# A change to a kernel

A Trainium2 kernel in Tile. Each change is traced through the code before it is run; then its result is given, and at the end why.

## The inputs

From the reference program:

~~~python
D_MODEL = 1024
BATCH = 1
SEQ = 256
DEPTH = 2
CHUNK = 64
QBLK = 128
A_HEADS = 4
A_DQK = 64
A_DV = 2 * A_DQK
B_HEADS = 4
B_DH = 128
C_HEADS = 4
C_DK = 128
C_DV = 256
ROPE_BASE = 10000.0
N_BRANCH = 3
D_FF = 2816
CONV_W = 3
LN_EPS = 1e-5
ALPHA = (2 * DEPTH) ** 0.25
BETA = (8 * DEPTH) ** -0.25
SPLITS = (A_HEADS * 2 * A_DQK, A_HEADS * 2 * A_DQK, A_HEADS * A_DV,
          B_HEADS * B_DH, B_HEADS * B_DH, B_HEADS * B_DH, B_HEADS,
          C_HEADS * C_DK, C_HEADS * C_DK, C_HEADS * C_DV, C_HEADS * C_DV,
          N_BRANCH * D_MODEL)
D_IN = int(sum(SPLITS))
SPLIT_IDX = tuple(int(v) for v in np.cumsum(SPLITS)[:-1])
N_MIXERS = 2
N_EVEN = (DEPTH + 1) // 2
N_ODD = DEPTH // 2
ALPHA_2 = (2.0 * DEPTH) ** 0.25
BETA_INIT = (8.0 * DEPTH) ** -0.25
GDN_K_HEADS = 4
GDN_V_HEADS = 8
GDN_HEAD_K = 128
GDN_HEAD_V = 128
GDN_KDIM = GDN_K_HEADS * GDN_HEAD_K
GDN_VDIM = GDN_V_HEADS * GDN_HEAD_V
GDN_CONV = 4
GDN_CHUNK = 64
GDN_QKV = 2 * GDN_KDIM + GDN_VDIM
def setup_inputs(seed=0):
    out = dict(first_inputs(seed))
    for name, value in second_inputs(seed + 1).items():
        if name != "x":
            out[name + "_2"] = value
    return out
def setup_inputs(seed=0):
    import zlib
    import numpy as np
    out = dict(_drawn_inputs(seed))
    spreads = {}
    factors = {'b_in': 4.112,
     'lam_q1': 43.81,
     'lam_k1': 5.207,
     'lam_q2': 8.0,
     'lam_k2': 5.32,
     'g_diff': 8.0,
     'g_ret': 8.0,
     'b_conv': 8.0,
     'a_norm_w_2': 18.332,
     'b_b_in_2': 5.057,
     'b_sinks_2': 8.0,
     'rel_bias_2': 3.052}
    for name, (base, spread) in spreads.items():
        noise = np.random.default_rng([zlib.crc32(name.encode()), seed]).standard_normal(out[name].shape)
        drawn = base * np.exp(spread * noise) if base else spread * noise
        out[name] = __import__('jax').numpy.asarray(drawn.astype(out[name].dtype))
    for name, factor in factors.items():
        out[name] = (out[name] * factor).astype(out[name].dtype)
    return out
~~~

## The kernel

This version passes the check below. Parts that the changes do not touch are left out, as marked.

~~~python
import math
from contextlib import ExitStack
import numpy as np
import concourse.bass as bass
from concourse import mybir
from concourse.masks import make_identity
F32 = mybir.dt.float32
F32R = mybir.dt.float32r
U32 = mybir.dt.uint32
I32 = mybir.dt.int32
AF = mybir.ActivationFunctionType
ALU = mybir.AluOpType
AX = mybir.AxisListType
PSUM = bass.MemoryType.PSUM
ALPHA = 4.0 ** 0.25
EPS = 1e-5
CAP = 128
class K:
    def __init__(self, ctx, tc, nraw=5, nhl=2, nunit=18):
        self.nunit = nunit
        self.tc, self.nc = tc, tc.nc
        self.xp = ctx.enter_context(tc.tile_pool(name="xp", bufs=1))
        self.dram = ctx.enter_context(tc.tile_pool(name="dram", bufs=1, space=bass.MemoryType.DRAM))
# ... lines 24 to 29 stand in the diff
        self.ps = ctx.enter_context(tc.tile_pool(name="ps", bufs=1, space=PSUM))
        nc = self.nc
        self.ident = self.const.tile([128, 128], F32, name="ident")
        make_identity(nc, self.ident)
        self.ones = self.const.tile([128, 128], F32, name="ones")
        nc.vector.memset(self.ones, 1.0)
        self.nhalf = self.const.tile([128, 8], F32, name="nhalf")
        nc.vector.memset(self.nhalf, -0.5)
    def scope(self, ctx, nunit, nraw=0, nhl=0):
        tc = self.tc
        self.nunit = nunit
        self.raws, self.hls = self.raws[:1], self.hls[:1]
        if nraw:
            self.raws.append((ctx.enter_context(tc.tile_pool(name="raw2", bufs=nraw)), nraw))
        if nhl:
            self.hls.append((ctx.enter_context(tc.tile_pool(name="hl2", bufs=nhl)), nhl))
        self.act = ctx.enter_context(tc.tile_pool(name="act", bufs=1))
        self.sm = ctx.enter_context(tc.tile_pool(name="sm", bufs=2))
    def tick(self, n=1):
# ... lines 49 to 54 stand in the diff
        for p, b, *tags in pools:
            if n < b:
                return p, tags
            n -= b
    def unit(self, shape, name, dt=F32):
        n = int(np.prod(shape[1:]))
        t = self.act.tile([128, 1024], dt, tag="u", name=name, bufs=self.nunit)
        if len(shape) == 2:
            return t[:, :n]
        v = t[:, :n]
        if len(shape) == 3:
            return v.rearrange("p (a b) -> p a b", a=shape[1])
        return v.rearrange("p (a b c) -> p a b c", a=shape[1], b=shape[2])
    def xT(self):
        r = []
        for g in ("xh", "xl"):
            v = self.xp.tile([128, 2048], F32R, tag=g, name=g, bufs=1).rearrange("p (k n) -> p k n", k=8)
            r.append([v[:, 0:4, :], v[:, 4:8, :]])
        return tuple(r)
    def load(self, src, k, n):
        t = self.rotate(self.raws, self.nraw)[0].tile([128, 2048], F32, tag="raw", name="raw")
        self.nraw += 1
        v = t[:, : k * n].rearrange("p (k n) -> p k n", k=k)
        self.nc.sync.dma_start(v, src)
        return v
    def split(self, raw, k, n):
        pool, tags = self.rotate(self.hls, self.nhl)
        self.nhl += 1
        th, tl = tags or ("wh", "wl")
        h = pool.tile([128, 2048], F32R, tag=th, name="wh")
        l = pool.tile([128, 2048], F32R, tag=tl, name="wl")
# ... lines 86 to 92 stand in the diff
        self.nc.vector.tensor_tensor(lo, src, hi.bitcast(F32), op=ALU.subtract)
    def mm3(self, ps, xh, xl, wh, wl, start, stop):
# ... lines 95 to 101 stand in the diff
            n = min(4, nk - k0)
            pt = self.ps.tile([128, 4, 128], F32, tag="ms", name="pt", bufs=3)
            for j in range(n):
                nc.tensor.transpose(pt[:, j, :], x[:, (k0 + j) * 128:(k0 + j + 1) * 128], self.ident)
            if hi is not None:
                self.hilo(hi[k0 // 4][:, :n, t * 128:(t + 1) * 128], lo[k0 // 4][:, :n, t * 128:(t + 1) * 128], pt[:, :n, :])
            if f32 is not None:
                nc.scalar.activation(f32[k0 // 4][:, :n, t * 128:(t + 1) * 128], pt[:, :n, :], AF.Copy)
    def ln_stats(self, r):
        nc = self.nc
        st = self.sm.tile([128, 2, 6], F32, tag="st", name="st")
        for j in range(2):
            nc.vector.bn_stats(st[:, j, :], r[:, j * 512:(j + 1) * 512])
        mv = self.sm.tile([128, 2], F32, tag="mv", name="mv")
        nc.vector.bn_aggr(mv, st.rearrange("p a b -> p (a b)"))
        rs = self.sm.tile([128, 1], F32, tag="rs", name="rs")
        nc.vector.tensor_scalar_add(rs, mv[:, 1:2], EPS)
        nc.gpsimd.tensor_tensor(rs, rs, self.nhalf[:, :1], op=ALU.pow)
        return mv, rs
    def affine_T(self, x, t, A, B, hi=None, lo=None, f32=None):
        nc = self.nc
        for k0 in (0, 4):
            pt = self.ps.tile([128, 4, 128], F32, tag="ms", name="pt", bufs=3)
            for j in range(4):
                nc.tensor.transpose(pt[:, j, :], x[:, (k0 + j) * 128:(k0 + j + 1) * 128], self.ident)
            ts = slice(t * 128, (t + 1) * 128)
            if f32 is not None:
                h = f32[k0 // 4][:, :, ts]
            else:
                h = self.act.tile([128, 4, 128], F32, tag="tmp", name="hT", bufs=4)
            for j in range(4):
                k = k0 + j
                if j % 2:
                    nc.scalar.activation(h[:, j, :], pt[:, j, :], AF.Identity, bias=B[:, k:k + 1], scale=A[:, k:k + 1])
                else:
                    nc.vector.tensor_scalar(h[:, j, :], pt[:, j, :], A[:, k:k + 1], B[:, k:k + 1], op0=ALU.mult, op1=ALU.add)
            if hi is not None:
                self.hilo(hi[k0 // 4][:, :, ts], lo[k0 // 4][:, :, ts], h)
    def normalize(self, rt):
        nc = self.nc
        mv, rs = self.ln_stats(rt)
        nc.vector.tensor_scalar(rt, rt, mv[:, 0:1], rs, op0=ALU.subtract, op1=ALU.mult)
    def scale_rows(self, rt, g, b):
        self.nc.vector.tensor_tensor(rt, rt, g, op=ALU.mult)
        self.nc.vector.tensor_tensor(rt, rt, b, op=ALU.add)
SQB = 128 ** -0.5
def gemm_tok(s, xh, xl, w, nk, evac, chunks, rows=None, last_split=0):
    nc = s.nc
    for ci, c in enumerate(chunks):
        ps = [s.ps.tile([128, 512], F32, tag="mm", name="gm", bufs=3) for _ in range(2)]
# ... lines 152 to 159 left out
        def mms(t, k0, n, wh, wl):
            for k in range(n):
                kk = k0 + k
                s.mm3(ps[t], xh[kk // 4][:, kk % 4, t * 128:(t + 1) * 128], xl[kk // 4][:, kk % 4, t * 128:(t + 1) * 128],
                      wh[:, k, :], wl[:, k, :], start=(kk == 0), stop=(kk == nk - 1))
        for k0, n in main:
            r = s.load(wsrc[:, k0:k0 + n, :], n, 512)
            wh, wl = s.split(r, n, 512)
            for t in range(2):
                mms(t, k0, n, wh, wl)
# ... lines 170 to 178 left out
def gemm_T(s, xh, xl, wsrc, evac, ncol=256):
    nc = s.nc
    r = s.load(wsrc, 8, ncol)
    wh, wl = s.split(r, 8, ncol)
    ps = s.ps.tile([128, 2, 256], F32, tag="mm", name="gt", bufs=3)
    for b in range((ncol + 127) // 128):
        w = min(128, ncol - b * 128)
        o = ps[:w, b, :]
        for k in range(8):
            a = wh[:, k, b * 128:b * 128 + w]
# ... lines 189 to 193 left out
class Block1:
    def __init__(self, s, a):
        self.s, self.a = s, a
        nc = s.nc
        A = s.act
        self.cst = A.tile([128, CW], F32, tag="cst", name="cst")
# ... lines 200 to 211 left out
        self.cT = A.tile([128, 8], F32, tag="cT", name="cT")
        craw = A.tile([128, 8], F32, tag="craw", name="craw")
        nc.gpsimd.dma_start(craw, a["cT"])
        nc.scalar.activation(self.cT, craw, AF.Silu)
        self.onesr = A.tile([128, 128], F32R, tag="onesr", name="onesr")
        nc.vector.tensor_copy(self.onesr, s.ones)
        self.bada = []
        for l in range(2):
            t = A.tile([128, 48], F32, tag="bada%d" % l, name="bada")
            nc.gpsimd.dma_start(t, a["b_adaT"][l])
            self.bada.append(t)
        self.lnc = A.tile([128, 2, 2, 2, 8], F32, tag="lnc", name="lnc")
        nc.gpsimd.dma_start(self.lnc, a["lnc"])
        self.rowi = A.tile([1, 128], F32R, tag="rowi", name="rowi")
        self.keyi = A.tile([1, 64], F32R, tag="keyi", name="keyi")
# ... lines 227 to 234 left out
    def brow(self, src):
        t = self.s.act.tile([128, 512], F32, tag="brow", name="brow", bufs=2)
        self.s.nc.gpsimd.dma_start(t, src.to_broadcast([128, 512]))
# ... lines 238 to 251 left out
    def ada_split(self, acc):
# ... lines 253 to 255 left out
        nc.gpsimd.tensor_tensor(t[:, 1, :], acc, t[:, 0, :].bitcast(F32), op=ALU.subtract)
# ... lines 257 to 290 left out
    def background(self, tasks):
# ... lines 292 to 297 left out
        self.s.bg.extend(q)
    def col(self, name):
        return self.s.sm.tile([128, 8], F32, tag="col", name=name, bufs=12)
    def lncols(self, l, i):
        return self.lnc[:, l, i, 0, :], self.lnc[:, l, i, 1, :]
    def lnrows(self, l, i):
# ... lines 304 to 306 left out
        s.nc.gpsimd.dma_start(g, a["ln_g"][l, i:i + 1, :].to_broadcast([128, 1024]))
        s.nc.gpsimd.dma_start(b, a["ln_b"][l, i:i + 1, :].to_broadcast([128, 1024]))
        return g, b
    def fuse(self, l, i, sc1, sh):
        nc = self.s.nc
        g, b = self.lncols(l, i)
        A, B = self.col("A"), self.col("B")
        nc.vector.tensor_tensor(B, b, sc1, op=ALU.mult)
        nc.vector.tensor_tensor(B, B, sh, op=ALU.add)
        nc.vector.tensor_tensor(A, g, sc1, op=ALU.mult)
        return A, B
    def lam(self, l):
# ... lines 319 to 321 left out
        nc.gpsimd.dma_start(v, a["lam"][l:l + 1, :].to_broadcast([128, 256]))
# ... lines 323 to 326 left out
        nc.vector.reduce_sum(e, pr, axis=AX.X)
        nc.scalar.activation(e, e, AF.Exp)
        nl = s.sm.tile([128, 1], F32, tag="nlam", name="nlam", bufs=1)
        nc.vector.scalar_tensor_tensor(nl, e[:, 1:2], -lam_init, e[:, 0:1], op0=ALU.add, op1=ALU.subtract)
        return nl
    def mixer(self, l, xh, xl):
        s, nc, a = self.s, self.s.nc, self.a
        A = s.act
# ... lines 335 to 340 left out
        gd = A.tile([128, 512], F32, tag="gd", name="gd")
        nc.gpsimd.dma_start(gd, a["g_diff"][l:l + 1, :].to_broadcast([128, 512]))
# ... lines 343 to 367 left out
        gemm_tok(s, xh, xl, wN, 8, evv(av), [0], rows=bN)
# ... lines 369 to 372 left out
        gemm_tok(s, xh, xl, wN, 8, evv(bv), [1], rows=bN)
# ... lines 374 to 379 left out
        gemm_tok(s, xh, xl, wN, 8, self.ev_rot(cT), [2, 3], rows=bN)
# ... lines 381 to 383 left out
        gemm_tok(s, xh, xl, wN, 8, ev_cv, [4, 5], rows=bN)
# ... lines 385 to 395 left out
        gemm_tok(s, xh, xl, wN, 8, ev_cg, [6, 7], rows=bN)
# ... lines 397 to 415 left out
    def merge(self, l, br, xh, xl, yh, yl, m, wN, bN, sig=None):
# ... lines 417 to 419 left out
        for h in range(2):
            sg = sig[h] if sig is not None else self.gate(l, br, h, xh, xl, wN, bN)
            def ev(c, t, ps, b):
# ... lines 423 to 425 left out
                else:
                    tmp = s.act.tile([128, 512], F32, tag="tmp", name="mtmp", bufs=4)
                    nc.vector.tensor_tensor(tmp, ps, sg[:, t, :], op=ALU.mult)
                    nc.vector.tensor_tensor(mv, mv, tmp, op=ALU.add)
# ... lines 430 to 437 left out
    def attn_a(self, aT, av, nl, gd):
# ... lines 439 to 441 left out
        for t in range(2):
            kw = 128 * (t + 1)
            po = s.ps.tile([128, 4, 128], F32, tag="ms", name="po", bufs=3)
            for hp in range(2):
                p, sm = [], []
                for m in range(2):
# ... lines 448 to 454 left out
                    nc.vector.reduce_max(mx, S[:, :, :kw], axis=AX.X)
                    nc.vector.tensor_scalar(mx, mx, -sc, None, op0=ALU.mult)
                    pm = s.act.tile([128, 2, 256], F32, tag="tmp", name="pa", bufs=4)
# ... lines 458 to 469 left out
            o = s.act.tile([128, 4, 128], F32, tag="tmp", name="oa", bufs=4)
# ... lines 471 to 488 left out
    def forget(self, l, xh, xl):
# ... lines 490 to 492 left out
        wh = s.sm.tile([128, 8, 4], F32R, tag="wbfh", name="wbfh", bufs=1)
        wl = s.sm.tile([128, 8, 4], F32R, tag="wbfl", name="wbfl", bufs=1)
        s.hilo(wh, wl, w)
        b = s.sm.tile([4, 1], F32, tag="bbf", name="bbf", bufs=1)
        nc.gpsimd.dma_start(b, a["b_bf"][l])
        z = small_T(s, xh, xl, wh, wl, 4, b)
# ... lines 499 to 504 left out
        nc.vector.scalar_tensor_tensor(logf, z, 0.0, nax, op0=ALU.min, op1=ALU.subtract)
# ... lines 506 to 517 left out
    def attn_b(self, bqk, bv, nlf, Fq):
        s, nc = self.s, self.s.nc
        y = (lambda u: [u[:, 0, :], u[:, 1, :]])(s.unit([128, 2, 512], "yb"))
        for t in range(2):
            kw = 128 * (t + 1)
            po = s.ps.tile([128, 4, 128], F32, tag="ms", name="po", bufs=3)
            for h in range(4):
# ... lines 525 to 529 left out
                p = s.act.tile([128, 256], F32, tag="tmp", name="pb", bufs=4)
                nc.vector.scalar_tensor_tensor(p[:, :kw], S[:, :kw], Fq[:, t, h:h + 1], self.maskB[:, 256 - kw:], op0=ALU.add, op1=ALU.add)
                mx = s.sm.tile([128, 1], F32, tag="mxb", name="mxb")
                nc.vector.reduce_max(mx, p[:, :kw], axis=AX.X)
# ... lines 534 to 540 left out
    def ev_rot(self, cT):
        s, nc = self.s, self.s.nc
        def ev(c, t, ps, b):
            z = s.act.tile([128, 4, 2, 64], F32, tag="tmp", name="zr", bufs=4)
# ... lines 545 to 547 left out
            cb = self.cos[:, t, None, :].to_broadcast([128, 4, 64])
            sb = self.sin[:, t, None, :].to_broadcast([128, 4, 64])
# ... lines 550 to 554 left out
            nc.vector.tensor_tensor(r[:, :, 0, :], r[:, :, 0, :], u[:, :, 0, :], op=ALU.subtract)
# ... lines 556 to 562 left out
    def attn_c(self, cT, cv, gs):
        s, nc = self.s, self.s.nc
        y = [s.unit([128, 1024], "yc") for _ in range(2)]
        for h in range(4):
# ... lines 567 to 569 left out
            P = s.act.tile([128, 384], F32, tag="tmp", name="Pc", bufs=4)
# ... lines 571 to 582 left out
            rs = s.sm.tile([128, 2], F32, tag="rsc", name="rsc")
            nc.vector.tensor_scalar_add(rs, mv[:, :, 1], EPS)
            nc.gpsimd.tensor_tensor(rs, rs, s.nhalf[:, :2], op=ALU.pow)
            for t in range(2):
                yv = y[t][:, hs]
                nc.vector.tensor_scalar(yv, po[:, t, :], mv[:, t, 0:1], rs[:, t:t + 1], op0=ALU.subtract, op1=ALU.mult)
                nc.vector.tensor_tensor(yv, yv, gs[t][:, hs], op=ALU.mult)
        return y
    def ffn(self, l, xh, xl):
        s, nc, a = self.s, self.s.nc, self.a
        wc = s.sm.tile([128, 22, 4], F32, tag="wc", name="wc", bufs=1)
        nc.gpsimd.dma_start(wc, a["conv"][l])
        hh = [s.unit([128, 4, 256], "hTh", F32R) for _ in range(6)]
        hl = [s.unit([128, 4, 256], "hTl", F32R) for _ in range(6)]
        for i in range(11):
            pu = []
            gemm_T(s, xh, xl, a["w_up"][l, i], pu.append)
            gemm_T(s, xh, xl, a["w_up"][l, 11 + i], pu.append)
            u, g = pu
            cv = s.act.tile([128, 2, 256], F32, tag="tmp", name="cvu", bufs=4)
            for b in range(2):
                j = 2 * i + b
                nc.scalar.activation(cv[:, b, :], u[:, b, :], AF.Identity, bias=wc[:, j, 3:4], scale=wc[:, j, 2:3])
                for q in (1, 0):
                    d = 2 - q
                    nc.vector.scalar_tensor_tensor(cv[:, b, d:], u[:, b, :256 - d], wc[:, j, q:q + 1], cv[:, b, d:], op0=ALU.mult, op1=ALU.add)
            ge = s.act.tile([128, 2, 256], F32, tag="tmp", name="geu", bufs=4)
            nc.scalar.activation(ge, cv, AF.Gelu)
            nc.vector.tensor_tensor(ge, ge, g, op=ALU.mult)
            j = 2 * (i % 2)
            s.hilo(hh[i // 2][:, j:j + 2, :], hl[i // 2][:, j:j + 2, :], ge)
        return hh, hl
    def resid(self, l, i, xh, xl, w, nk, x, gt, A, B):
        s, nc = self.s, self.s.nc
        g, b = self.lnrows(l, i)
        hh, hl = s.xT()
        def ev(c, t, ps, _):
            cs = slice(c * 512, (c + 1) * 512)
            tmp = s.act.tile([128, 512], F32, tag="tmp", name="rtmp", bufs=4)
            nc.vector.tensor_tensor(tmp, ps, gt[:, cs], op=ALU.mult)
            nc.vector.scalar_tensor_tensor(x[:, t, cs], x[:, t, cs], ALPHA, tmp, op0=ALU.mult, op1=ALU.add)
            if c == 1:
# ... lines 625 to 632 stand in the diff
        xh, xl = s.xT()
        xT = [s.unit([128, 4, 256], "xT0") for _ in range(2)]
        for t in range(2):
            s.transpose_tok(x[:, t, :], t, f32=xT)
        sc, sh = self.col("sc"), self.col("sh")
        for h in range(2):
            for j, d in ((1, sc), (0, sh)):
                self.ada_col(0, j, h, self.ada_acc(0, j, h), d)
            hs = xT[h]
            for k in range(4):
                kk = h * 4 + k
                if k % 2:
                    nc.scalar.activation(hs[:, k, :], hs[:, k, :], AF.Identity, bias=sh[:, kk:kk + 1], scale=sc[:, kk:kk + 1])
                else:
                    nc.vector.tensor_scalar(hs[:, k, :], hs[:, k, :], sc[:, kk:kk + 1], sh[:, kk:kk + 1], op0=ALU.mult, op1=ALU.add)
            for q in range(2):
                qs = slice(2 * q, 2 * q + 2)
                s.hilo(xh[h][:, qs, :], xl[h][:, qs, :], hs[:, qs, :])
        for l in range(2):
            sc2, sh2 = self.col("sc2"), self.col("sh2")
            gt1, gt2 = s.unit([128, 1024], "gt1"), s.unit([128, 1024], "gt2")
            self.background(self.ada_tasks(l, 4, sc2) + self.ada_tasks(l, 3, sh2) + self.ada_tasks(l, 2, gt1))
            mh, ml = self.mixer(l, xh, xl)
            s.tick(len(s.bg))
            A, B = self.fuse(l, 0, sc2, sh2)
            xh, xl = self.resid(l, 0, mh, ml, lambda c: a["w_out"][l, c], 8, x, gt1, A, B)
            tasks = self.ada_tasks(l, 5, gt2)
            if l == 0:
                sc1, sh1 = self.col("sc1"), self.col("sh1")
                tasks += self.ada_tasks(1, 1, sc1) + self.ada_tasks(1, 0, sh1)
            self.background(tasks)
            fh, fl = self.ffn(l, xh, xl)
            s.tick(len(s.bg))
            A, B = self.fuse(l, 1, sc1, sh1) if l == 0 else nxt
            xh, xl = self.resid(l, 1, fh, fl, lambda c: a["w_down"][l, c], 22, x, gt2, A, B)
        return xh, xl
def small_T(s, xh, xl, wh, wl, n, bias):
    nc = s.nc
    ps = s.ps.tile([128, 256], F32, tag="ms", name="zT", bufs=3)
    o = ps[:n, :]
    for k in range(8):
        nc.tensor.matmul(o, wh[:, k, :], xh[k // 4][:, k % 4, :], start=(k == 0), stop=False)
        nc.tensor.matmul(o, wh[:, k, :], xl[k // 4][:, k % 4, :], start=False, stop=False)
# ... lines 676 to 688 left out
def consts():
# ... lines 690 to 693 left out
    D = []
    for h in range(4):
        g = 1.0 - 2.0 ** (-5.0 - h)
        d = k[None] - i[:, None]
        D.append(np.where(d >= 0, np.exp(np.log(g) * np.maximum(d, 0)), 0.0) * 128 ** -0.5)
    D = np.stack(D, 1).reshape(128, 1024).astype(np.float32)
# ... lines 700 to 703 left out
    return np.ascontiguousarray(np.concatenate([tri, mb, D, cs, sn], 1))
# ... lines 705 to 707 left out
GEPS = 1e-6
SQ = 128 ** -0.5
NEG = -1e30
class Block2:
    def __init__(self, s, a):
        self.s, self.a = s, a
        nc = s.nc
        c = s.act.tile([128, CW2], F32, tag="cst", name="cst2")
        nc.gpsimd.dma_start(c, a["cst2"])
        o = 0
        def take(n):
            nonlocal o
            v = c[:, o:o + n]
            o += n
            return v
        self.triblk = take(128)
        self.blk1 = take(128)
        self.half = [take(128), take(128)]
        self.tri64 = take(64)
        self.maskT = take(64)
        self.maskL = take(64)
        self.e4 = take(16).rearrange("p (h m) -> p h m", h=4)
    def lnrows(self, i, j):
        s, a = self.s, self.a
        g = s.unit([128, 1024], "lng")
        b = s.unit([128, 1024], "lnb")
        s.nc.gpsimd.dma_start(g, a["ln_g2"][i, j:j + 1, :].to_broadcast([128, 1024]))
        s.nc.gpsimd.dma_start(b, a["ln_b2"][i, j:j + 1, :].to_broadcast([128, 1024]))
        return g, b
    def resid(self, i, j, xh, xl, w, nk, x, transposed=True):
        s, nc = self.s, self.s.nc
        g, b = self.lnrows(i, j)
        A, B = s.lnc2[:, i, j, 0, :], s.lnc2[:, i, j, 1, :]
        T = s.xT() if transposed else None
        xT = None if transposed else [s.unit([128, 4, 256], "xTf") for _ in range(2)]
        def ev(c, t, ps, _):
            xv = x[:, t, c * 512:(c + 1) * 512]
            nc.vector.scalar_tensor_tensor(xv, xv, ALPHA, ps, op0=ALU.mult, op1=ALU.add)
            if c == 1:
                s.normalize(x[:, t, :])
                if transposed:
                    s.affine_T(x[:, t, :], t, A, B, *T)
# ... lines 750 to 758 stand in the diff
        nc.gpsimd.dma_start(wc, a["gdn_conv"])
        normw = s.sm.tile([128, 128], F32, tag="normw", name="normw", bufs=1)
        nc.gpsimd.dma_start(normw, a["gdn_norm"].to_broadcast([128, 128]))
        kT = s.unit([128, 4, 256], "kT")
        qT = s.unit([128, 4, 256], "qT")
        vb = [s.unit([128, 8, 128], "vb") for _ in range(2)]
        def conv(i, dst):
            def ev(u):
                cv = s.act.tile([128, 2, 256], F32, tag="tmp", name="cvg", bufs=4)
                for b in range(2):
                    j = 2 * i + b
                    nc.scalar.activation(cv[:, b, :], u[:, b, :], AF.Copy, scale=wc[:, j, 3:4])
                    for q in (2, 1, 0):
                        d = 3 - q
                        nc.vector.scalar_tensor_tensor(cv[:, b, d:], u[:, b, :256 - d], wc[:, j, q:q + 1], cv[:, b, d:], op0=ALU.mult, op1=ALU.add)
                if dst is not None:
                    j = 2 * (i % 2)
                    nc.scalar.activation(dst[:, j:j + 2, :], cv, AF.Silu)
                    return
                nc.scalar.activation(cv, cv, AF.Silu)
                h0 = 2 * (i - 4)
                pt = s.ps.tile([128, 2, 2, 128], F32, tag="ms", name="ptv", bufs=3)
                for t in range(2):
                    for b in range(2):
                        nc.tensor.transpose(pt[:, t, b, :], cv[:, b, t * 128:(t + 1) * 128], s.ident)
                for t in range(2):
                    nc.vector.tensor_tensor(vb[t][:, h0:h0 + 2, :], pt[:, t], bvs[:, t, h0:h0 + 2, None].to_broadcast([128, 2, 128]), op=ALU.mult)
            return ev
        def norms(src):
            pn = s.ps.tile([128, 256], F32, tag="ms", name="pn", bufs=3)
            for u in range(2):
                sq = s.act.tile([128, 2, 256], F32, tag="tmp", name="sqg", bufs=4)
                nc.scalar.activation(sq, src[:, 2 * u:2 * u + 2, :], AF.Square)
                for b in range(2):
                    h = 2 * u + b
                    nc.tensor.matmul(pn[:4, :], self.e4[:, h, :], sq[:, b, :], start=(h == 0), stop=(h == 3))
            sn = s.sm.tile([4, 256], F32, tag="zsT", name="nrm", bufs=1)
            nc.scalar.activation(sn, pn[:4, :], AF.Copy)
            pt = s.ps.tile([128, 2, 4], F32, tag="ms", name="nt", bufs=3)
            for t in range(2):
                nc.tensor.transpose(pt[:, t, :], sn[:, t * 128:(t + 1) * 128], s.ident[:4, :4])
            r = s.sm.tile([128, 2, 4], F32, tag="ssq", name="ssq")
            nc.vector.tensor_scalar_add(r, pt, GEPS)
            return r
        def rep2(v):
            return v[:, :, :, None].to_broadcast([128, 2, 4, 2])
# ... lines 805 to 823 left out
        A = s.unit([128, 2, 8, 64], "A")
        QT = s.unit([128, 2, 8, 64], "QT")
        for t in range(2):
            d = s.act.tile([128, 8, 64], F32, tag="tmp", name="dg", bufs=4)
            nc.vector.tensor_tensor(d, pf[t], gcum[:, t, :, None].to_broadcast([128, 8, 64]), op=ALU.subtract)
            nc.vector.scalar_tensor_tensor(A[:, t], d, -1.0, self.maskL[:, None, :].to_broadcast([128, 8, 64]), op0=ALU.mult, op1=ALU.add)
            nc.vector.tensor_tensor(QT[:, t], d, self.maskT[:, None, :].to_broadcast([128, 8, 64]), op=ALU.add)
            nc.scalar.activation(A[:, t], A[:, t], AF.Exp)
            nc.scalar.activation(QT[:, t], QT[:, t], AF.Exp)
        def inner(rhs, t, name):
            pk_ = s.ps.tile([128, 4, 64], F32, tag="ms", name=name, bufs=3)
            for p in range(2):
                tk = slice(t * 128 + p * 64, t * 128 + p * 64 + 64)
                for kh in range(4):
                    nc.tensor.matmul(pk_[p * 64:(p + 1) * 64, kh], kT[:, kh, tk], rhs[:, kh, tk], start=True, stop=True)
            return pk_[:, :, None, :].to_broadcast([128, 4, 2, 64])
        def v4(u):
            return u.rearrange("p (k r) i -> p k r i", r=2)
        for t in range(2):
            pk_ = inner(kT, t, "pkk")
            nc.vector.tensor_tensor(v4(A[:, t]), v4(A[:, t]), pk_, op=ALU.mult)
            nc.vector.tensor_tensor(A[:, t], A[:, t], b2[:, t, :, None].to_broadcast([128, 8, 64]), op=ALU.mult)
        D = self.inverse_diag(A)
        nkb = [s.unit([128, 8, 128], "nkb") for _ in range(2)]
        kd = [s.unit([128, 8, 128], "kd") for _ in range(2)]
        for t in range(2):
            pt = s.ps.tile([128, 4, 128], F32, tag="ms", name="ptk", bufs=3)
            for kh in range(4):
                nc.tensor.transpose(pt[:, kh, :], kT[:, kh, t * 128:(t + 1) * 128], s.ident)
            pb = pt[:, :, None, :].to_broadcast([128, 4, 2, 128])
            for dst, sc in ((nkb[t], nbe), (kd[t], egl)):
                sv = sc[:, t].rearrange("p (k r) -> p k r", r=2)[:, :, :, None].to_broadcast([128, 4, 2, 128])
                nc.vector.tensor_tensor(dst.rearrange("p (k r) d -> p k r d", r=2), sv, pb, op=ALU.mult)
        for i in (0, 1):
            gemm_T(s, xh, xl, a["gdn_in_T"][i], conv(i, qT))
        sq_ = norms(qT)
        rq = rsqrt(sq_)
        fq = s.sm.tile([128, 2, 8], F32, tag="fq", name="fq", bufs=1)
        nc.vector.tensor_scalar(h2(fq), rep2(rq), SQ, None, op0=ALU.mult)
        for t in range(2):
            pk_ = inner(qT, t, "pqk")
            nc.vector.tensor_tensor(v4(QT[:, t]), v4(QT[:, t]), pk_, op=ALU.mult)
        for i in range(4, 8):
            gemm_T(s, xh, xl, a["gdn_in_T"][i], conv(i, None))
        zs = [s.unit([128, 1024], "zs") for _ in range(2)]
        def ev_z(c, t, ps, _):
            v = zs[t][:, c * 512:(c + 1) * 512]
            nc.scalar.activation(v, ps, AF.Silu)
# ... lines 872 to 878 stand in the diff
                r = slice(p * 64, (p + 1) * 64)
                pw = s.ps.tile([128, 8, 64], F32, tag="dn", name="pw", bufs=2)
                for h in range(8):
                    nc.tensor.matmul(pw[:, h, :], nkb[t][r, h, :], U[r, t, h, :], start=True, stop=True)
                nc.scalar.activation(nw[t][:, p], pw, AF.Copy)
        st = None
        o = [s.unit([128, 8, 128], "og") for _ in range(2)]
        for c in range(4):
            t, p = c // 2, c % 2
            r = slice(p * 64, (p + 1) * 64)
            tk = slice(c * 64, c * 64 + 64)
            if p == 0:
                vn = s.unit([128, 8, 128], "vn")
            if c < 3:
                sn = s.unit([128, 8, 128], "st")
            for g in range(2):
                pv = s.ps.tile([128, 4, 128], F32, tag="dn", name="pvn", bufs=2)
                for q in range(4):
                    h = g * 4 + q
                    ov = pv[r, q, :]
                    nc.tensor.matmul(ov, U[r, t, h, :], vb[t][r, h, :], start=True, stop=(c == 0))
                    if c > 0:
                        nc.tensor.matmul(ov, nw[t][:, p, h, :], st[:, h, :], start=False, stop=True)
                nc.scalar.activation(vn[r, g * 4:(g + 1) * 4, :], pv[r], AF.Copy)
            if c < 3:
                for g in range(2):
                    pst = s.ps.tile([128, 4, 128], F32, tag="ms", name="pst", bufs=3)
                    for q in range(4):
                        h = g * 4 + q
                        nc.tensor.matmul(pst[:, q, :], kd[t][r, h, :], vn[r, h, :], start=True, stop=True)
                        if c > 0:
                            nc.vector.scalar_tensor_tensor(sn[:, h, :], st[:, h, :], dl[:, c, h:h + 1], pst[:, q, :], op0=ALU.mult, op1=ALU.add)
                    if c == 0:
                        nc.scalar.activation(sn[:, g * 4:(g + 1) * 4, :], pst, AF.Copy)
            for g in range(2):
                if c > 0:
                    p1 = s.ps.tile([128, 4, 128], F32, tag="mm", name="po1", bufs=3)
                    for q in range(2):
                        kh = g * 2 + q
                        nc.tensor.matmul(p1[r, 2 * q:2 * q + 2, :], qT[:, kh, tk], st[:, 2 * kh:2 * kh + 2, :], start=True, stop=True)
                p2 = s.ps.tile([128, 4, 128], F32, tag="mm", name="po2", bufs=3)
                for q in range(4):
# ... lines 921 to 925 left out
                else:
                    nc.vector.tensor_tensor(ov, p1[r], eg[r, t, g * 4:(g + 1) * 4, None].to_broadcast([64, 4, 128]), op=ALU.mult)
# ... lines 928 to 948 left out
    def gates(self, xh, xl):
# ... lines 950 to 952 left out
        wh = s.sm.tile([128, 8, 16], F32R, tag="wbah", name="wbah", bufs=1)
        wl = s.sm.tile([128, 8, 16], F32R, tag="wbal", name="wbal", bufs=1)
        s.hilo(wh, wl, w)
        z = small_T(s, xh, xl, wh, wl, 16, None)
        par = s.sm.tile([128, 2, 8], F32, tag="par", name="par", bufs=1)
        nc.gpsimd.dma_start(par[:, 0, :], a["gdn_alog"].to_broadcast([128, 8]))
        nc.gpsimd.dma_start(par[:, 1, :], a["gdn_dt"].to_broadcast([128, 8]))
        def sm(name):
            return s.sm.tile([128, 2, 8], F32, tag=name, name=name, bufs=1)
        beta = sm("beta")
        nc.scalar.activation(beta, z[:, :, 0:8], AF.Sigmoid)
        ea = s.sm.tile([128, 8], F32, tag="ea", name="ea", bufs=1)
        nc.scalar.activation(ea, par[:, 0, :], AF.Exp)
        xx = sm("xx")
        nc.vector.tensor_tensor(xx, z[:, :, 8:16], par[:, 1:2, :].to_broadcast([128, 2, 8]), op=ALU.add)
        e = sm("eabs")
        nc.vector.scalar_tensor_tensor(e, xx, -1.0, xx, op0=ALU.mult, op1=ALU.min)
        nc.scalar.activation(e, e, AF.Exp)
        nc.vector.tensor_scalar_add(e, e, 1.0)
        nc.scalar.activation(e, e, AF.Ln)
        nc.vector.scalar_tensor_tensor(xx, xx, 0.0, e, op0=ALU.max, op1=ALU.add)
        g = sm("g")
        nc.vector.scalar_tensor_tensor(g, xx, -1.0, ea[:, None, :].to_broadcast([128, 2, 8]), op0=ALU.mult, op1=ALU.mult)
        gc, eg, egl = sm("gc"), sm("eg"), sm("egl")
        dl = s.sm.tile([128, 4, 8], F32, tag="dl", name="dl", bufs=1)
        pg = s.ps.tile([128, 8, 8], F32, tag="ms", name="pg", bufs=3)
        for t in range(2):
            nc.tensor.matmul(pg[:, t, :], self.triblk, g[:, t, :], start=True, stop=True)
            nc.tensor.matmul(pg[:, 2 + t, :], self.blk1, g[:, t, :], start=True, stop=True)
            for p in range(2):
                nc.tensor.matmul(pg[:, 4 + 2 * t + p, :], self.half[p], g[:, t, :], start=True, stop=True)
        nc.vector.tensor_copy(gc, pg[:, 0:2, :])
        nc.scalar.activation(eg, gc, AF.Exp)
        nc.vector.tensor_tensor(egl, pg[:, 2:4, :], gc, op=ALU.subtract)
        nc.scalar.activation(egl, egl, AF.Exp)
        nc.scalar.activation(dl, pg[:, 4:8, :], AF.Exp)
        pfs = []
        for t in range(2):
            rg = s.act.tile([128, 8, 64], F32, tag="tmp", name="rg", bufs=4)
            nc.vector.tensor_tensor(rg, self.tri64[:, None, :].to_broadcast([128, 8, 64]), g[:, t, :, None].to_broadcast([128, 8, 64]), op=ALU.mult)
            pf = s.ps.tile([128, 8, 64], F32, tag="dn", name="pf", bufs=2)
            nc.tensor.matmul(pf, self.blk1, rg, start=True, stop=True)
            pfs.append(pf)
        return beta, eg, egl, gc, pfs, dl
    def inverse_diag(self, A):
        s, nc = self.s, self.s.nc
        d1 = s.dram.tile([4, 8, 2, 32, 32], F32, name="d1")
        d1v = d1.rearrange("(t p) h b i j -> p b i t h j", p=2)
        for p in range(2):
# ... lines 1002 to 1034 stand in the diff
        T, U = TU
        for t in range(2):
            pq = s.ps.tile([128, 8, 32], F32, tag="dn", name="pq", bufs=2)
            pu = s.ps.tile([128, 8, 32], F32, tag="dn", name="pu", bufs=2)
            Q = s.act.tile([128, 8, 32], F32, tag="pT", name="Q", bufs=3)
            for p in range(2):
                lo, hi = slice(64 * p, 64 * p + 32), slice(64 * p + 32, 64 * p + 64)
                for h in range(8):
                    nc.tensor.matmul(pq[lo, h, :], A[hi, t, h, 0:32], U[hi, t, h, 32:64], start=True, stop=True)
                nc.scalar.activation(Q[lo], pq[lo], AF.Copy)
            for p in range(2):
                lo = slice(64 * p, 64 * p + 32)
                for h in range(8):
                    nc.tensor.matmul(pu[lo, h, :], T[lo, t, h, :], Q[lo, h, :], start=True, stop=True)
                nc.scalar.activation(U[lo, t, :, 32:64], pu[lo], AF.Copy, scale=-1.0)
        return U
    def ffn(self, xh, xl):
        s, nc, a = self.s, self.s.nc, self.a
        hh = [s.unit([128, 4, 256], "hTh", F32R) for _ in range(6)]
        hl = [s.unit([128, 4, 256], "hTl", F32R) for _ in range(6)]
        for i in range(11):
            pu = []
            gemm_T(s, xh, xl, a["ffn_gate"][i], pu.append)
            gemm_T(s, xh, xl, a["ffn_up"][i], pu.append)
            g, u = pu
            ge = s.act.tile([128, 2, 256], F32, tag="tmp", name="ges", bufs=4)
            nc.scalar.activation(ge, g, AF.Silu)
            nc.vector.tensor_tensor(ge, ge, u, op=ALU.mult)
            j = 2 * (i % 2)
            s.hilo(hh[i // 2][:, j:j + 2, :], hl[i // 2][:, j:j + 2, :], ge)
        return hh, hl
    def bias_table(self):
        s, nc, a = self.s, self.s.nc, self.a
        c3 = s.unit([128, 768], "cst3")
        nc.gpsimd.dma_start(c3, a["cst3"])
        rb = s.sm.tile([32, 16], F32, tag="rb", name="rb", bufs=1)
        nc.gpsimd.dma_start(rb, a["rel_bias"])
        pb = s.ps.tile([128, 384], F32, tag="ms", name="pbias", bufs=3)
        nc.tensor.matmul(pb[:16, :], rb, c3[:32, :384], start=True, stop=True)
        tb = s.act.tile([16, 384], F32, tag="tmp", name="tb", bufs=4)
        nc.vector.tensor_tensor(tb, pb[:16, :], c3[:16, 384:], op=ALU.add)
        dr = s.dram.tile([16, 128, 384], F32, name="dr")
        nc.gpsimd.dma_start(dr, tb[:, None, :].to_broadcast([16, 128, 384]))
# ... lines 1078 to 1087 left out
    def swa(self, xh, xl, bias):
# ... lines 1089 to 1094 left out
        nc.gpsimd.dma_start(sink, a["sinks"].to_broadcast([128, 16]))
# ... lines 1096 to 1101 left out
        def ev_v(ps):
            vT = s.act.tile([128, 256], F32, tag="tmp", name="vT", bufs=4)
# ... lines 1104 to 1118 left out
        for g in range(4):
            gemm_T(s, xh, xl, a["swa_in_q"][g], ev_q(g))
            kv = g // 2
            for t in range(2):
# ... lines 1123 to 1125 left out
                for par in range(2):
# ... lines 1127 to 1131 left out
                    p = s.act.tile([128, 2, 256], F32, tag="tmp", name="ps", bufs=4)
# ... lines 1133 to 1136 left out
                    nc.vector.reduce_max(mx, pv, axis=AX.X)
# ... lines 1138 to 1154 left out
                    pT = s.act.tile([128, 2, 2, 128], F32, tag="tmp", name="pTs2", bufs=4)
# ... lines 1156 to 1161 left out
    def run1(self, x, T):
        a = self.a
        y = self.gdn(*T)
        T = self.resid(0, 0, *y, lambda c: a["gdn_out"][c], 8, x)
        dr = self.bias_table()
        h = self.ffn(*T)
        return self.resid(0, 1, *h, lambda c: a["ffn_down"][c], 22, x), dr
    def run2(self, x, T, dr):
        a = self.a
        y = self.swa(*T, self.bias(dr))
# ... lines 1172 to 1198 left out
def moe(s, x, xT, a, out):
# ... lines 1200 to 1203 left out
    nc.gpsimd.dma_start(lng, a["ln_g2"][1, 1:2, :].to_broadcast([128, 1024]))
    nc.gpsimd.dma_start(lnb, a["ln_b2"][1, 1:2, :].to_broadcast([128, 1024]))
# ... lines 1206 to 1218 left out
    for t in range(2):
        lgT_ps = s.ps.tile([128, 128], F32, tag="ms", name="lgT", bufs=3)
        for k in range(8):
            nc.tensor.matmul(lgT_ps[:E, :], wr[:, k, :], xT[k // 4][:, k % 4, t * 128:(t + 1) * 128], start=(k == 0), stop=(k == 7))
# ... lines 1223 to 1235 left out
        nc.vector.tensor_tensor(w[:, 0:1], mx[:, 1:2], mx[:, 0:1], op=ALU.subtract)
# ... lines 1237 to 1257 left out
    nc.vector.reduce_max(cmax, cp[:, :E], axis=AX.X)
    cint = s.sm.tile([128, 1], I32, tag="cint", name="cint")
    nc.vector.tensor_copy(cint, cmax)
    def expert(e, base, ein=None):
# ... lines 1262 to 1281 left out
        def down(c, hT):
            for h in range(2):
                r = s.load(w("moe_down", e, h)[:, c * 4:(c + 1) * 4, :], 4, 512)
                wh, wl = s.split(r, 4, 512)
                for k in range(4):
                    s.mm3(dn[h], hT[:, 0, k, :], hT[:, 1, k, :], wh[:, k, :], wl[:, k, :], start=(c == 0 and k == 0), stop=(c == NCH - 1 and k == 3))
        pend = None
        for c in range(NCH):
            acts = []
            for nm in ("moe_gate", "moe_up"):
                pg = s.ps.tile([128, 512], F32, tag="mm", name="pg_" + nm, bufs=3)
                for p in range(2):
                    r = s.load(w(nm, e, c)[:, p * 4:(p + 1) * 4, :], 4, 512)
                    wh, wl = s.split(r, 4, 512)
                    for k in range(4):
                        kk = p * 4 + k
                        s.mm3(pg, xgh[:, kk, :], xgl[:, kk, :], wh[:, k, :], wl[:, k, :], start=(kk == 0), stop=(kk == 7))
# ... lines 1299 to 1301 left out
            hh = s.act.tile([128, 512], F32, tag="tmp", name="hh", bufs=4)
# ... lines 1303 to 1331 left out
    for t in range(2):
# ... lines 1333 to 1337 left out
        nc.vector.tensor_scalar(rt, rt, mv[:, 0:1], rs, op0=ALU.subtract, op1=ALU.mult)
# ... lines 1339 to 1341 left out
def block(tc, a, out):
    nc = tc.nc
    with ExitStack() as ctx:
# ... lines 1345 to 1349 left out
        with ExitStack() as c1:
            s.scope(c1, 18)
            b1 = Block1(s, a)
            T = b1.run(x, b1.lncols(1, 1))
            b2 = Block2(s, a)
            T, dr = b2.run1(x, T)
        with ExitStack() as c2:
            s.scope(c2, 15, nraw=4)
            xT = b2.run2(x, T, dr)
            s.hls.append((s.xp, 1, "xh", "xl"))
            moe(s, x, xT, a, out)
def pack1(i):
# ... lines 1362 to 1364 left out
    o["cT"] = f(i["c"][0].reshape(8, 128).T)
# ... lines 1366 to 1372 left out
    T = np.r_[0:1024, 1536:2560]
    N = np.r_[1024:1536, 2560:3072, 3076:9220]
    o["w_in_T"] = f(np.stack([pk(w[l][:, T], 256) for l in range(2)]))
    o["w_in_N"] = f(np.stack([pk(w[l][:, N]) for l in range(2)]))
    o["w_bf"] = f(np.stack([w[l][:, 3072:3076].reshape(8, 128, 4).transpose(1, 0, 2) for l in range(2)]))
    o["b_in_T"] = f(b[:, T].reshape(2, 16, 128).transpose(0, 2, 1))
# ... lines 1379 to 1388 left out
def pack2(i):
# ... lines 1390 to 1407 left out
    o["swa_b"] = f(np.concatenate([b[:1024], b[kd], b[1152:]]).reshape(11, 128).T)
# ... lines 1409 to 1435 left out
~~~

## The check

Each version is built for the chip and then run in the instruction-level simulator with its race detector on. The run must end, and the outputs must be finite and agree with the reference within bounds. A version can fail by a data race, a semaphore race, a deadlock, NaN or inf, wrong values, a read of memory that it has not written, or a refusal by the build. The simulator fills memory that was never written with NaN and refuses most reads of bytes that still belong to an earlier tile. Tile gives a tile its slot at its first write; tiles of one tag take their slots in the order in which the code first writes them, while other ready work may be reordered; a deadlock over slots is found when the kernel is built. The race detector takes semaphore waits and drains, with what follows from them, as order. Queue order serves between TensorE's matmuls and transposes, except in the row-tile case below; on another engine it does not order a compute instruction's write after an earlier compute instruction's read, whatever the distance. It also counts as data races, when nothing orders them, two engines on one PSUM bank and 32-partition quadrant, reads included; two matmuls from different row tiles of one tiling mode into one bank and quadrant; and two Pool instructions in which different Q7 cores both read or both write the same 16 partitions, the cores being counted from each operand's start partition. A wait on an engine's compute instruction covers its earlier compute instructions. Most reads of SBUF or PSUM bytes last written under another tensor's name are refused, padding included.

## Change 1, to the kernel above

~~~diff
--- before.py
+++ after.py
@@ -24,6 +24,7 @@
         self.raws, self.nraw = [], 0
         self.hls, self.nhl = [], 0
         self.bg = []
+        self.npool = 0
         self.const = ctx.enter_context(tc.tile_pool(name="const", bufs=1))
         self.raws.append((ctx.enter_context(tc.tile_pool(name="raw", bufs=nraw)), nraw))
         self.hls.append((ctx.enter_context(tc.tile_pool(name="hl", bufs=nhl)), nhl))
@@ -49,6 +50,9 @@
         for _ in range(n):
             if self.bg:
                 self.bg.pop(0)()
+    def later(self, f, wait=3):
+        self.npool = 2
+        self.bg = [lambda: None] * wait + [f] + self.bg
     @staticmethod
     def rotate(pools, n):
         n %= sum(b for _, b, *_ in pools)
@@ -86,7 +90,11 @@
         hv = h[:, : k * n].rearrange("p (k n) -> p k n", k=k)
         lv = l[:, : k * n].rearrange("p (k n) -> p k n", k=k)
         self.nc.scalar.activation(hv, raw, AF.Copy)
-        self.nc.vector.tensor_tensor(lv, raw, hv.bitcast(F32), op=ALU.subtract)
+        eng = self.nc.vector
+        if self.npool:
+            eng = self.nc.gpsimd
+            self.npool -= 1
+        eng.tensor_tensor(lv, raw, hv.bitcast(F32), op=ALU.subtract)
         return hv, lv
     def hilo(self, hi, lo, src):
         self.nc.scalar.activation(hi, src, AF.Copy)
@@ -95,7 +103,7 @@
         nc = self.nc
         nc.tensor.matmul(ps, xh, wh, start=start, stop=False)
         nc.tensor.matmul(ps, xh, wl, start=False, stop=False)
-        nc.tensor.matmul(ps, xl, wh, start=False, stop=stop)
+        self.last_mm = nc.tensor.matmul(ps, xl, wh, start=False, stop=stop)
     def transpose_tok(self, x, t, hi=None, lo=None, f32=None, nk=8):
         nc = self.nc
         for k0 in range(0, nk, 4):
@@ -625,8 +633,7 @@
                 s.normalize(x[:, t, :])
                 s.affine_T(x[:, t, :], t, A, B, hh, hl)
         gemm_tok(s, xh, xl, w, nk, ev, [0, 1], last_split=2)
-        for t in range(2):
-            s.scale_rows(x[:, t, :], g, b)
+        s.later(lambda: [s.scale_rows(x[:, t, :], g, b) for t in range(2)])
         return hh, hl
     def run(self, x, nxt):
         s, nc, a = self.s, self.s.nc, self.a
@@ -750,9 +757,12 @@
                 else:
                     s.affine_T(x[:, t, :], t, A, B, f32=xT)
         gemm_tok(s, xh, xl, w, nk, ev, [0, 1], last_split=2)
+        if transposed:
+            s.later(lambda: [s.scale_rows(x[:, t, :], g, b) for t in range(2)])
+            return T
         for t in range(2):
             s.scale_rows(x[:, t, :], g, b)
-        return T if transposed else xT
+        return xT
     def gdn(self, xh, xl):
         s, nc, a = self.s, self.s.nc, self.a
         wc = s.sm.tile([128, 16, 4], F32, tag="wc2", name="wc2", bufs=1)
@@ -872,7 +882,8 @@
             nc.vector.tensor_tensor(v.rearrange("p (h d) -> p h d", h=4), v.rearrange("p (h d) -> p h d", h=4),
                                     normw[:, None, :].to_broadcast([128, 4, 128]), op=ALU.mult)
         gemm_tok(s, xh, xl, lambda c: a["gdn_in_z"][c], 8, ev_z, [0, 1])
-        U = self.inverse_merge(A, D)
+        with s.tc.issue_after(s.last_mm.ins):
+            U = self.inverse_merge(A, D)
         nw = [s.unit([128, 2, 8, 64], "nw") for _ in range(2)]
         for t in range(2):
             for p in range(2):
@@ -1002,33 +1013,36 @@
             for b in range(2):
                 r = slice(64 * p + 32 * b, 64 * p + 32 * b + 32)
                 for t in range(2):
-                    nc.gpsimd.dma_start(d1v[p, b][:, t], A[r, t, :, 32 * b:32 * b + 32])
+                    nc.scalar.dma_start(d1v[p, b][:, t], A[r, t, :, 32 * b:32 * b + 32])
         L = s.unit([128, 32, 32], "L")[:64]
-        nc.gpsimd.dma_start(L, d1.rearrange("c h b i j -> (c h b) i j"))
+        nc.scalar.dma_start(L, d1.rearrange("c h b i j -> (c h b) i j"))
         Xt = s.unit([128, 1024], "X")
         X = Xt[:64].rearrange("p (i j) -> p i j", i=32)
         tmp = s.unit([128, 32, 32], "Xtmp")[:64]
-        nc.vector.memset(Xt[:64], 0.0)
-        nc.vector.memset(Xt[:64, 0:1024:33], 1.0)
+        g = nc.gpsimd
+        g.memset(Xt[:64], 0.0)
+        g.memset(Xt[:64, 0:1024:33], 1.0)
         for j in range(31):
             n, w = 31 - j, j + 1
             tv = tmp[:, :n, :w]
-            nc.vector.tensor_tensor(tv, L[:, j + 1:, j:j + 1].to_broadcast([64, n, w]), X[:, j:j + 1, :w].to_broadcast([64, n, w]), op=ALU.mult)
-            nc.vector.tensor_tensor(X[:, j + 1:, :w], X[:, j + 1:, :w], tv, op=ALU.subtract)
-        nc.vector.tensor_copy(L.rearrange("p i j -> p j i"), X)
+            g.tensor_tensor(tv, L[:, j + 1:, j:j + 1].to_broadcast([64, n, w]), X[:, j:j + 1, :w].to_broadcast([64, n, w]), op=ALU.mult)
+            g.tensor_tensor(X[:, j + 1:, :w], X[:, j + 1:, :w], tv, op=ALU.subtract)
+        Xr = s.unit([128, 32, 32], "Xr")[:64]
+        g.tensor_copy(Xr.rearrange("p i j -> p j i"), X)
         d2 = s.dram.tile([2, 4, 8, 2, 32, 32], F32, name="d2")
-        nc.gpsimd.dma_start(d2[0].rearrange("c h b i j -> (c h b) i j"), X)
-        nc.gpsimd.dma_start(d2[1].rearrange("c h b i j -> (c h b) i j"), L)
-        T = s.act.tile([128, 2, 8, 32], F32, tag="tmp", name="Tg", bufs=4)
+        T = s.unit([128, 2, 8, 32], "Tg")
         U = s.unit([128, 2, 8, 64], "U")
-        nc.gpsimd.memset(U, 0.0)
+        g.memset(U, 0.0)
+        q = nc.gpsimd
+        q.dma_start(d2[0].rearrange("c h b i j -> (c h b) i j"), X)
+        q.dma_start(d2[1].rearrange("c h b i j -> (c h b) i j"), Xr)
         d2v = d2.rearrange("w (t p) h b i j -> w p b i t h j", p=2)
         for p in range(2):
             for t in range(2):
                 for b in range(2):
                     r = slice(64 * p + 32 * b, 64 * p + 32 * b + 32)
-                    nc.gpsimd.dma_start(U[r, t, :, 32 * b:32 * b + 32], d2v[1, p, b][:, t])
-                nc.gpsimd.dma_start(T[64 * p:64 * p + 32, t], d2v[0, p, 0][:, t])
+                    q.dma_start(U[r, t, :, 32 * b:32 * b + 32], d2v[1, p, b][:, t])
+                q.dma_start(T[64 * p:64 * p + 32, t], d2v[0, p, 0][:, t])
         return T, U
     def inverse_merge(self, A, TU):
         s, nc = self.s, self.s.nc
~~~

### Trace

1. The diff, hunk by hunk.
 - `npool` counter, starting at 0.
 - `later(f, wait=3)` sets `npool = 2` and puts three no-ops and `f` at the front of `bg`.
 - `split` sends its subtraction to GpSimd while `npool` is non-zero (tiles `raw`, `wh`, `wl`).
 - `mm3` stores its third matmul in `last_mm`.
 - Block1 `resid` defers `scale_rows` on `x`, `g`, `b` through `later`.
 - Block2 `resid` does the same when `transposed`.
 - `gdn` wraps `inverse_merge` in `issue_after(s.last_mm.ins)`.
 - `inverse_diag` moves the `d1` and `L` DMAs to the scalar queue, its arithmetic to GpSimd, gives the transposed copy a new unit `Xr`, and moves `T` from tag `tmp` to tag `u`.

2. `split` on GpSimd: are the operands legal? `raw`, `hv` and `lv` are all SBUF tiles from `raw` and `hl`, so the PSUM prohibition does not apply. The kernel already uses `nc.gpsimd.tensor_tensor(t[:, 1, :], acc, ...)` with ALU.subtract in `ada_split`. ScalarE writes `hv` first, and Tile places the wait. With `npool = 2`, the first two splits decrement it 2, 1, 0 and the third returns to VectorE. Values are unchanged.

3. `inverse_diag` data. `Xt[:64]` is memset to 0, then `0:1024:33` gives 32 diagonal elements of 1.
 - j=0: n=31, w=1, `tmp[:, :31, :1]` is written before it is read, and X rows 1..31 are reduced.
 - j=15: n=16, w=16.
 - j=30: n=1, w=31, so row 31 is last.
 These are the former formulas. GpSimd lacks an order between its cores across instructions, as the Trainium skill's page on the GPSIMD engine says. Here every operand of the loop starts at partition 0 and spans 64 partitions, so cores 0 to 3 work on their own 16 partitions each time. Tile tracks the RAW and WAR pairs.

4. `Xr`: who writes it before the DMA reads it? `g.tensor_copy(Xr.rearrange("p j i" view), X)` fills all 32×32 elements on 64 partitions, and `d2[1]` takes exactly `Xr[:64]`. `T` holds 2·8·32 = 512 elements in a 1024-element unit. Its partitions 0..31 and 64..95 are loaded, and `inverse_merge` reads only `T[lo]`, which are those. `U` is memset before its diagonal blocks arrive. No unwritten read appears here.

5. Scalar-queue DMAs of `A` and `L`: plain fp32 copies, no cast, legal on HWDGE. `d1` is a Tile DRAM tile, so the wait between its eight writes and the read of `L` is generated. Queue identity is not relied upon.

6. Slots of tag `u`, 18 of them. In `gdn` at the end of `inverse_diag`: kT, A, QT, L, X, Xtmp, Xr, Tg, U make 9. Adding nkb×2, kd×2 and qT makes 14, and the deferred lng/lnb pair makes 16. Then vb×2 gives 18 and zs×2 reuses the slots of L, X, Xtmp and Xr, which free on GpSimd and DMA work that does not wait for the zs tiles. In the recurrence QT, U, qT, vb×2, kd×2, zs×2, nw×2, og×2, vn and two st tiles make 16 live. No cycle over slots follows from the printed units.

7. `issue_after`: could the edge close a cycle? `last_mm` is the last matmul of the `gdn_in_z` GEMM, provided its `mms` closures use `mm3`, which is printed. The merge is traced later on the same engine, and the z GEMM needs neither `U` nor `nw`. The edge points forward only. `.ins` on a matmul result is not shown elsewhere, but the call form matches an edge on an instruction.

8. Deferred scaling in Block1. `bg` becomes [noop, noop, noop, f, ...]. After `resid(l, 0)`, `s.tick(len(s.bg))` following `ffn` flushes it before the next `resid` updates `x`. After `resid(0, 1)` the flush after `mixer` does it. The other readers of `x` before each flush, such as `normalize` and the transposes, are already traced. Hence `x` is scaled in time.

9. After `resid(1, 1)` of Block1 the four entries remain. `gdn` has eight `gemm_T` calls and a `gemm_tok` of two chunks. The lines that call `tick` inside those helpers are left out. Block1's `background` depends on such ticks, so `f` most plausibly runs in `gdn`, with its c1 tiles still open. The same holds for `resid(0, 0)` of Block2, with 22 `gemm_T` calls in `ffn`.

10. What flushes the entry from `return self.resid(0, 1, *h, ...), dr` in `run1`? `transposed` defaults to True, so `s.later(...)` runs and `return T` follows at once. `run1` ends there, and `with ExitStack() as c1` closes on the next line. No `tick` stands between. `scope(c2, 15, nraw=4)` is printed whole and does not touch `bg`.

11. So `f` is still pending when the c1 pools close. Its closure holds `g, b` from `s.unit(..., "lng")` and `"lnb"`, units of the c1 `act` pool. c2 opens new `raw2`, `act` and `sm` pools in the space that c1 gave back. `f` is popped only by a later tick, in `run2`, after c2 tiles have begun to be traced. `scale_rows` then reads `g` and `b` through a pool that no longer owns the bytes. All other c1 constants printed for Block2 (`triblk`, `e4`, the masks) are used only by the printed `gdn` code, while `lnc2` hangs on `s`, so this is a new kind of access. Whether Tile keeps a closed pool's tile alive for a later accessor, the Trainium skill does not say.

12. Weighing. Arithmetic, engine legality, slots and the PE edge close. The one open fault is the deferred `scale_rows` that crosses the c1 boundary. It is certain on every schedule, being fixed at trace time. If releases follow every accessor, even late ones, the version would run correctly. Otherwise c2's tiles overwrite the affine rows, and the read meets another tile's bytes. The forecast is that the read of `lng` and `lnb` after their pool closed is refused, with a moderate chance that Tile's dependency tracking carries it through.

Verdict before the run: it reads memory that it has not written, or goes out of bounds (chance of passing: 40 in 100).

### Result

The version passed the check.

## Why change 1 passed

A near version was refused by the build:

~~~text
ValueError: Not enough space for pool "sm" with 8.46875 kb per partition, max_allocated=0 in MemoryType.SB. There was 7.0625 kb per partition left
  Pool allocated at kernel.py:48
  line 1447, in kernel: block(tc, a, out)
  line 1358, in block: with ExitStack() as ctx:
~~~

From that version to this one:

~~~diff
--- before.py
+++ after.py
@@ -1031,5 +1031,5 @@
         g.tensor_copy(Xr.rearrange("p i j -> p j i"), X)
         d2 = s.dram.tile([2, 4, 8, 2, 32, 32], F32, name="d2")
-        T = s.act.tile([128, 2, 8, 32], F32, tag="Tg", name="Tg")
+        T = s.unit([128, 2, 8, 32], "Tg")
         U = s.unit([128, 2, 8, 64], "U")
         g.memset(U, 0.0)
~~~

The tightest place is SBUF space in `inverse_diag`, because the change takes `T` out of tag `tmp` and adds `Xr`. Both become units: `T = s.unit([128, 2, 8, 32], "Tg")` and `Xr = s.unit([128, 32, 32], "Xr")[:64]`. `unit` allocates with `tag="u"` and `bufs=self.nunit`, and c1 sets 18 by `s.scope(c1, 18)`, so neither adds a byte; they only compete for slots.

The near version gave `T` its own tag: `s.act.tile([128, 2, 8, 32], F32, tag="Tg", name="Tg")`. That is 512 fp32 values, 2 KiB per partition in `act`, whose default is `bufs=1`. Its build stopped because `sm` needed 8.46875 KiB and 7.0625 were left, 1.40625 short. Returning 2 KiB leaves 9.0625, which fits with 0.59375 KiB to spare. The 8.46875 and 7.0625 come from the message and the 2 KiB from the tile's shape; that tiles of one tag share slots is a rule of the language. The message does not say which scope, but c1 is likely, since `gdn` runs there.

The deferred `scale_rows` also holds. A tile's release depends on all its accessors, and scheduling happens when the whole context exits, so a late closure still counts as an accessor of `g` and `b`.

On a chip. No chip run of this version is shown, and a pass in the simulator leaves that open.

The trace in hindsight. Steps 11 and 12 went wrong. Step 11 took `with ExitStack() as c1` closing as the moment when the bytes of "lng" and "lnb" change owner, and step 12 called the fault "certain on every schedule". The language ties a release to every accessor and schedules at the end, so `scale_rows` traced in c2 keeps its inputs. The pass fits this, though the popping line is not printed.

The space question was not visited at all: step 6 counts slots of tag `u`, but no step notes that `s.unit` adds no bytes while a separate tag would. `unit`'s `tag="u"` and `bufs=self.nunit` showed it. The total could not be formed, but growth of zero could.

Step 9's "eight `gemm_T` calls" in `gdn` is an inference and not a false count: the printed loops `for i in (0, 1)` and `for i in range(4, 8)` give six, and the two blocks that fill `kT` are not printed. Step 4 misquotes the copy, which is `g.tensor_copy(Xr.rearrange("p i j -> p j i"), X)`.

To carry over. When a change moves a tile to another tag, compare the bytes that the old and new tags reserve, not only the live slots. When work is deferred past a pool's scope, check whether release follows the tile's accessors before calling it stale.
